# A change to a kernel

A Trainium2 kernel in Tile. Each change is traced through the code before it is run; then its result is given, and at the end why.

## The inputs

From the reference program:

~~~python
D_MODEL = 1024
BATCH = 1
SEQ = 1024
DEPTH = 2
HEAD_DIM = 64
SB_HEADS = 4
MLA_HEADS = 6
MLA_Q_RANK = 256
MLA_KV_RANK = 128
MLA_NOPE = 64
MLA_ROPE = 32
MLA_V = 64
MLA_QK = MLA_NOPE + MLA_ROPE
ROPE_THETA = 10000.0
SW_HEADS = 6
SW_KV_HEADS = 2
WINDOW = 128
REL_BUCKETS = 32
REL_MAX_DIST = 128
BLOCK = 128
D_FF = 2816
CONV_W = 3
EPS = 1e-6
NEG = -1e30
D_MIX = SB_HEADS * HEAD_DIM + MLA_HEADS * MLA_V + SW_HEADS * HEAD_DIM
IN_SPLITS = (SB_HEADS * HEAD_DIM, SB_HEADS * HEAD_DIM, SB_HEADS * HEAD_DIM,
             MLA_Q_RANK, MLA_KV_RANK, MLA_ROPE,
             SW_HEADS * HEAD_DIM, SW_KV_HEADS * HEAD_DIM, SW_KV_HEADS * HEAD_DIM)
D_IN = 3 * SB_HEADS * HEAD_DIM + MLA_Q_RANK + MLA_KV_RANK + MLA_ROPE + (SW_HEADS + 2 * SW_KV_HEADS) * HEAD_DIM
kernel_name = 'hybrid_sb_mla_swa_convffn_block'
~~~

The reference program's inputs, by name, type and shape:

~~~text
x: float32 [1, 1024, 1024]
c: float32 [1, 1024]
positions: int32 [1, 1024]
rel_table: float32 [32, 6]
norm1_g: float32 [2, 1024]
norm2_g: float32 [2, 1024]
w_ada: float32 [2, 1024, 6144]
b_ada: float32 [2, 6144]
w_in: float32 [2, 1024, 1824]
mla_cq_g: float32 [2, 256]
w_uq: float32 [2, 256, 576]
mla_ckv_g: float32 [2, 128]
w_ukv: float32 [2, 128, 768]
mla_qn_g: float32 [2, 96]
mla_kn_g: float32 [2, 96]
sw_qn_g: float32 [2, 64]
sw_kn_g: float32 [2, 64]
sw_sinks: float32 [2, 6]
w_out: float32 [2, 1024, 1024]
w_up: float32 [2, 1024, 5632]
conv_w: float32 [2, 3, 5632]
conv_b: float32 [2, 5632]
w_down: float32 [2, 2816, 1024]
~~~

## The kernel

This version passes the check below. Parts that the changes do not touch are left out, as marked.

~~~python
import math
from contextlib import ExitStack
import numpy as np
import concourse.bass as bass
import concourse.tile as tile
from concourse import bass_utils, mybir
from concourse.masks import make_identity
from concourse._compat import with_exitstack
F32 = mybir.dt.float32
F32R = mybir.dt.float32r
BF16 = mybir.dt.bfloat16
I32 = mybir.dt.int32
AF = mybir.ActivationFunctionType
ALU = mybir.AluOpType
AX = mybir.AxisListType
PSUM = bass.MemoryType.PSUM
DRAM = bass.MemoryType.DRAM
P = 128
S = 1024
D = 1024
NB = S // P
KB = D // P
DEPTH = 2
NF = 22
EPS = 1e-6
NEG = -1e30
G4 = 36
WHL = 8
WRAW = 3
C_N1, C_N2, C_BADA, C_CW, C_CB = 0, 8, 16, 64, 196
C_CQG, C_CKVG, C_QN, C_KN, C_SQ, C_SK = 240, 242, 243, 244, 245, 246
NCOL = 247
R_QR, R_KR, R_SINK = 0, 32, 64
NROW = 70
@with_exitstack
def hybrid_trunk(ctx, tc, x, cT, pos, rel, w_ada, w_sbqk, w_g3, w_g1, w_g2, w_uq, w_ukv,
                 w_out, w_up, w_down, cols, rows, onehot, invf, out, dbg=None):
    nc = tc.nc
    dbg = dbg or {}
    const = ctx.enter_context(tc.tile_pool(name="const", bufs=1))
    sml = ctx.enter_context(tc.tile_pool(name="sml", bufs=2))
    big = ctx.enter_context(tc.tile_pool(name="big", bufs=G4))
    wp = ctx.enter_context(tc.tile_pool(name="wp", bufs=WHL))
    ps = ctx.enter_context(tc.tile_pool(name="ps", bufs=2, space=PSUM))
    dr = ctx.enter_context(tc.tile_pool(name="dr", bufs=1, space=DRAM))
    act, dve, pool, pe = nc.scalar, nc.vector, nc.gpsimd, nc.tensor
    def g4(shape, dt=F32, name="g"):
        return big.tile(shape, dt, tag="g4", name=name)
    def psA(name="pa"):
        return ps.tile([P, S], F32, tag="A", bufs=2, name=name)
    def psB(name="pb"):
        return ps.tile([P, 512], F32, tag="B", bufs=4, name=name)
    def mm(o, lh, rh, start, stop):
        pe.matmul(o, lh, rh, start=start, stop=stop)
    def mm3(o, lh, rh, first, last):
        mm(o, lh[0], rh[0], first, False)
        mm(o, lh[0], rh[1], False, False)
        mm(o, lh[1], rh[0], False, last)
    def f(ap):
        return ap.bitcast(F32)
    ident = const.tile([P, P], F32, name="ident")
    make_identity(nc, ident)
    identb = const.tile([P, P], BF16, name="identb")
    dve.tensor_copy(identb[:], ident[:])
    ones = const.tile([P, P], F32, name="ones")
    dve.memset(ones[:], 1.0 / D)
    one1 = const.tile([P, 1], F32, name="one1")
    dve.memset(one1[:], 1.0)
    eps1 = const.tile([P, 1], F32, name="eps1")
# ... lines 70 to 84 stand in the diff
        nc.sync.dma_start(ct[:], cols[l])
        colt.append(ct)
        rt = const.tile([P, NROW], F32, name=f"row{l}")
        nc.sync.dma_start(rt[:], rows[l:l + 1, :].to_broadcast([P, NROW]))
        rowt.append(rt)
    sil = const.tile([P, KB], F32, name="sil")
    nc.sync.dma_start(sil[:], cT)
    last_silu = [act.activation(sil[:], sil[:], AF.Silu)]
    xT = []
    xin = []
    for b in range(NB):
        t = g4([P, D], name=f"xin{b}")
        nc.sync.dma_start(t[:], x[b * P:(b + 1) * P, :])
        xin.append(t)
    for k in range(KB):
        q = psA(f"xtp{k}")
        for b in range(NB):
            pe.transpose(q[:, b * P:(b + 1) * P], xin[b][:, k * P:(k + 1) * P], ident[:])
        t = g4([P, S], name=f"xT0_{k}")
        (dve.tensor_copy if k % 2 else act.copy)(t[:], q[:])
        xT.append(t)
    posi = const.tile([P, NB], I32, name="posi")
    nc.sync.dma_start(posi[:], pos)
    posf = const.tile([P, NB], F32, name="posf")
# ... lines 109 to 122 left out
    for dst, shift in ((sinT, 0.0), (cosT, 0.25)):
# ... lines 124 to 138 left out
    tz = dr.tile([6, P, 384], F32, name="tz")
# ... lines 140 to 148 left out
    def rstd(v, n, tmp_name):
        r0 = sml.tile([P, n], F32, tag=f"r0{n}", bufs=1, name=f"r0_{tmp_name}")
        t = sml.tile([P, n], F32, tag=f"rt{n}", bufs=1, name=f"rt_{tmp_name}")
        act.activation(t[:], v, AF.Ln)
        act.activation(r0[:], t[:], AF.Exp, scale=-0.5)
        dve.tensor_tensor(t[:], r0[:], r0[:], op=ALU.mult)
        dve.tensor_tensor(t[:], t[:], v, op=ALU.mult)
        dve.tensor_scalar(t[:], t[:], -0.5, 1.5, op0=ALU.mult, op1=ALU.add)
        dve.tensor_tensor(v, t[:], r0[:], op=ALU.mult)
# ... lines 158 to 162 left out
        ins = act.preload_act_table_set("natural_log_exp_and_others")
        after(ins, last_silu)
        last_silu.clear()
        return ins
    def split_w(dram_ap, shape, name, lo_eng=None, hl_pool=None):
        raw = wp.tile(shape, F32, tag="wraw", bufs=WRAW, name=f"{name}_r")
        nc.sync.dma_start(raw[:], dram_ap)
        if hl_pool is None:
            hi = wp.tile(shape, F32R, tag="whl", name=f"{name}_h")
            lo = wp.tile(shape, F32R, tag="whl", name=f"{name}_l")
        else:
            hi = g4(shape, F32R, name=f"{name}_h")
            lo = g4(shape, F32R, name=f"{name}_l")
# ... lines 176 to 181 stand in the diff
    def ada_step(l, g, k):
        raw = wp.tile([P, 1024], F32, tag="wraw", bufs=WRAW, name=f"ada{l}_{g}_{k}")
        nc.sync.dma_start(raw[:], w_ada[l, k * P:(k + 1) * P, g * 1024:(g + 1) * 1024])
        if k == 0:
            acc = ada_acc[g] = g4([P, 1024], name=f"adac{l}_{g}")
            dve.tensor_scalar(acc[:], raw[:], sil[:, 0:1], None, op0=ALU.mult)
        else:
            acc = ada_acc[g]
            dve.scalar_tensor_tensor(acc[:], raw[:], sil[:, k:k + 1], acc[:],
                                     op0=ALU.mult, op1=ALU.add)
        if k == KB - 1:
            for hf in range(2):
                q = psB(f"adat{l}_{g}_{hf}")
                for j in range(4):
                    jj = hf * 4 + j
                    pe.transpose(q[:, j * P:(j + 1) * P], acc[:, jj * P:(jj + 1) * P], ident[:])
                c0 = g * 8 + hf * 4
                m = mods[l][:, c0:c0 + 4]
                dve.tensor_reduce(m, q[:].rearrange("p (a b) -> p a b", b=P), axis=AX.X, op=ALU.add)
                dve.tensor_tensor(m, m, colt[l][:, C_BADA + c0:C_BADA + c0 + 4], op=ALU.add)
                if g in (1, 4):
                    o = (0 if g == 1 else 8) + hf * 4
                    gcol = (C_N1 if g == 1 else C_N2) + hf * 4
                    dve.scalar_tensor_tensor(amod[l][:, o:o + 4], m, 1.0, colt[l][:, gcol:gcol + 4],
                                             op0=ALU.add, op1=ALU.mult)
    def norm_half(l, which, half, table=None):
        sl = slice(half * 512, half * 512 + 512)
        acc = g4([P, 512], name=f"nacc{l}{which}{half}")
        act.activation(acc[:], xT[0][:, sl], AF.Square)
        for k in range(1, KB):
            sq = g4([P, 512], name=f"nsq{k}")
# ... lines 213 to 242 left out
    def hslice(h, half, k, c0=0, n=512):
        return (h[half][0][k // 2][:, k % 2, c0:c0 + n], h[half][1][k // 2][:, k % 2, c0:c0 + n])
    def pv_unit(u, p0, p1, vget, mixrows, name):
        o = psB(f"o_{name}")
        nj = u + 1
        first = True
        for j in range(nj):
            last = j == u
            tp = psB(f"t_{name}_{j}")
            pt = g4([P, 2, 512], F32R, name=f"pt_{name}_{j}")
            if not last:
                order = [(2 * j, 0), (2 * j, 1), (2 * j + 1, 0), (2 * j + 1, 1)]
                c0 = 0
                kbs = (2 * j, 2 * j + 1)
            else:
                order = [None, (2 * j + 1, 1), (2 * j, 0), (2 * j, 1)]
                c0 = P
                kbs = (2 * j + 1, 2 * j)
            for c, e in enumerate(order):
                if e is not None:
                    src = (p0, p1)[e[1]]
                    pe.transpose(tp[:, c * P:(c + 1) * P], src[:, e[0] * P:(e[0] + 1) * P], ident[:])
            if last:
                pool.memset(f(pt[:, :, 0:P]), 0.0)
            act.copy(pt[:, 0, c0:], tp[:, c0:])
            dve.tensor_tensor(pt[:, 1, c0:], tp[:, c0:], f(pt[:, 0, c0:]), op=ALU.subtract)
            for i, kb in enumerate(kbs):
                v = vget(kb)
                for part in range(2):
                    mm(o[:, 0:256], v, pt[:, part, i * 256:(i + 1) * 256], first,
                       last and i == 1 and part == 1)
                    first = False
        combine(o, 256, mixrows(u * 256, 256), name)
    def combine(o, n, targets, name):
        row0 = targets[0][0]
        oth = 64 - row0
        tmp = sml.tile([P, 384], F32, tag="otmp", name=f"otmp_{name}")
        act.copy(tmp[row0:row0 + 64, :n], o[oth:oth + 64, :n])
        for (_, ap, c, cn) in targets:
            dve.tensor_tensor(ap, o[row0:row0 + 64, c:c + cn], tmp[row0:row0 + 64, c:c + cn], op=ALU.add)
    def scores(st, qhl, khl, i, mask):
        L = (i + 1) * P
        qs = tuple(t[:, i * P:(i + 1) * P] for t in qhl)
        for c in range(0, L, 512):
            n = min(512, L - c)
            nn = max(n, 256)
            diag = c + n == L
            mm(st[:, c:c + nn], qs[0], khl[0][:, c:c + nn], True, False)
            mm(st[:, c:c + nn], qs[0], khl[1][:, c:c + nn], False, False)
            mm(st[:, c:c + nn], qs[1], khl[0][:, c:c + nn], False, not diag)
            if diag:
                mm(st[:, L - P:L], identb[:], mask[:], False, True)
# ... lines 295 to 298 left out
    for l in range(DEPTH):
        col, row = colt[l], rowt[l]
# ... lines 301 to 320 left out
        ssl = sml.tile([P, 3, NB], F32, tag="ssl", name="ssl")
        g1t = []
# ... lines 323 to 332 left out
        g2t = []
        ssw = sml.tile([P, 8, NB], F32, tag="ssw", name="ssw")
        def ev2(b, q):
            if b % 2 == 0:
                g2t.append(g4([P, 2, 512], name=f"g2_{b}"))
            t = g2t[b // 2]
            act.copy(t[:, b % 2, :], q[:])
            sq = g4([P, 512], name="g2sq")
            act.activation(sq[:], q[:], AF.Square)
            dve.tensor_reduce(ssw[:, :, b], sq[:].rearrange("p (h d) -> p h d", d=64), axis=AX.X, op=ALU.add)
        token_major(w_g2, 512, ev2, "wg2")
        sbt = []
        for m in range(4):
            wh, wl = split_w(w_sbqk[l, m], [P, KB, P], f"wsb{m}", lo_eng=dve if m % 2 else pool)
            q = psA(f"sbp{m}")
            for half in range(2):
                for k in range(KB):
                    mm3(q[:, half * 512:half * 512 + 512], (wh[:, k, :], wl[:, k, :]),
                        hslice(h, half, k), k == 0, k == KB - 1)
            hi = g4([P, S], F32R, name=f"sbh{m}")
            lo = g4([P, S], F32R, name=f"sbl{m}")
            sc = 0.125 if m < 2 else 1.0
# ... lines 355 to 491 stand in the diff
            pool.tensor_tensor(ct[:, :, 16:32], cosT[:], gb, op=ALU.mult)
            pool.tensor_tensor(st[:, :, 0:16], sinT[:], gb, op=ALU.mult)
# ... lines 494 to 619 stand in the diff
        for k in range(KB):
            t = g4([P, S], name=f"x1_{l}_{k}")
            nc.sync.dma_start(t[:], xsp[k])
# ... lines 623 to 633 stand in the diff
        gate2 = mods[l][:, 40:48]
        h = []
        for half in range(2):
            sl = slice(half * 512, half * 512 + 512)
            for m in range(KB):
                q = psB(f"wo{m}_{half}")
                for k in range(KB):
                    mm3(q[:], (wo[m][0][:, k, :], wo[m][1][:, k, :]),
                        tuple(t[:, sl] for t in mhl[k]), k == 0, k == KB - 1)
                dve.scalar_tensor_tensor(xT[m][:, sl], q[:], gate1[:, m:m + 1], xT[m][:, sl],
                                         op0=ALU.mult, op1=ALU.add)
        for half in range(2):
            h.append(norm_half(l, 2, half))
        if dbg.get("stop") == "wout":
            break
        ada1 = [(g, k) for g in range(6) for k in range(KB)] if l + 1 < DEPTH else []
        pend = None
        def down(item):
            fi, (ah, al), (wh, wl) = item
            for half in range(2):
                sl = slice(half * 512, half * 512 + 512)
                for m in range(KB):
                    q = psB(f"dn{fi}_{half}_{m}")
                    ms = slice(m * P, (m + 1) * P)
# ... lines 658 to 660 left out
        for fi in range(NF):
            cv = []
            for gv in range(2):
                mb = gv * NF + fi
                wh, wl = split_w(w_up[l, mb], [P, KB, P], f"wu{fi}_{gv}")
# ... lines 666 to 709 left out
    sp = np.cumsum([0, 256, 256, 256, 256, 128, 32, 384, 128, 128])
    part = [w_in[:, :, sp[i]:sp[i + 1]] for i in range(9)]
# ... lines 712 to 717 left out
    swq = part[6].reshape(DEPTH, D, 2, 3, 64).transpose(0, 1, 3, 2, 4).reshape(DEPTH, D, 384)
# ... lines 719 to 753 left out
def kernel(**inputs):
# ... lines 755 to 758 left out
    for n in _ORDER:
        a = lay[n]
        arrays[f"in_{n}_dram"] = a
        args.append(nc.dram_tensor(f"in_{n}_dram", a.shape, mybir.dt.from_np(a.dtype), kind="ExternalInput").ap())
# ... lines 763 to 767 left out
~~~

## The check

Each version is built for the chip and then run in the instruction-level simulator with its race detector on. The run must end, and the outputs must be finite and agree with the reference within bounds. A version can fail by a data race, a semaphore race, a deadlock, NaN or inf, wrong values, a read of memory that it has not written, or a refusal by the build. The simulator fills memory that was never written with NaN and refuses most reads of bytes that still belong to an earlier tile. Tile gives a tile its slot at its first write; tiles of one tag take their slots in the order in which the code first writes them, while other ready work may be reordered; a deadlock over slots is found when the kernel is built.

## Change 1, to the kernel above

~~~diff
--- before.py
+++ after.py
@@ -70,15 +70,14 @@
     dve.memset(eps1[:], EPS)
     maskf = g4([P, P], name="maskf")
     masks = []
-    for strict in (True, False):
+    for n, (step, base, cm) in enumerate(((-1, -1, 1), (-1, 0, 1), (1, 0, -1))):
         dve.memset(maskf[:], 0.0)
-        pool.affine_select(out=maskf[:], in_=maskf[:], pattern=[[-1, P]],
-                           compare_op=ALU.is_ge, fill=NEG,
-                           base=-1 if strict else 0, channel_multiplier=1)
-        mb = const.tile([P, P], BF16, name=f"mask{int(strict)}")
+        pool.affine_select(out=maskf[:], in_=maskf[:], pattern=[[step, P]],
+                           compare_op=ALU.is_ge, fill=NEG, base=base, channel_multiplier=cm)
+        mb = const.tile([P, P], BF16, name=f"mask{n}")
         dve.tensor_copy(mb[:], maskf[:])
         masks.append(mb)
-    mask_strict, mask_causal = masks
+    mask_strict, mask_causal, mask_causalT = masks
     colt, rowt = [], []
     for l in range(DEPTH):
         ct = const.tile([P, NCOL], F32, name=f"col{l}")
@@ -176,6 +175,14 @@
         act.copy(hi[:], raw[:])
         (lo_eng or pool).tensor_tensor(lo[:], raw[:], f(hi[:]), op=ALU.subtract)
         return hi, lo
+    def weave(main, fill):
+        done = 0
+        for i, step in enumerate(main):
+            step()
+            want = (i + 1) * len(fill) // len(main)
+            while done < want:
+                fill[done]()
+                done += 1
     mods = [const.tile([P, 48], F32, name=f"mods{l}") for l in range(DEPTH)]
     amod = [const.tile([P, 16], F32, name=f"amod{l}") for l in range(DEPTH)]
     ada_acc = {}
@@ -355,137 +362,101 @@
             act.activation(hi[:], q[:], AF.Copy, scale=sc)
             dve.scalar_tensor_tensor(lo[:], q[:], sc, f(hi[:]), op0=ALU.mult, op1=ALU.subtract)
             sbt.append((hi, lo))
-        vst = []
+        vsb, vsw = [], []
         def ev3(b, q):
-            t = g4([P, 6, P], F32R, name=f"vst{b}")
+            if b % 2 == 0:
+                vsb.append(g4([P, 2, 4, P], F32R, name=f"vsb{b}"))
+            if b % 4 == 0:
+                vsw.append(g4([P, 4, 2, P], F32R, name=f"vsw{b}"))
             qq = q[:, :384].rearrange("p (h d) -> p h d", d=64)
-            act.copy(t[:, :, 0:64], qq)
-            dve.tensor_tensor(t[:, :, 64:128], qq, f(t[:, :, 0:64]), op=ALU.subtract)
-            vst.append(t)
+            for t, src in ((vsb[b // 2][:, b % 2], qq[:, 0:4]), (vsw[b // 4][:, b % 4], qq[:, 4:6])):
+                act.copy(t[:, :, 0:64], src)
+                dve.tensor_tensor(t[:, :, 64:128], src, f(t[:, :, 0:64]), op=ALU.subtract)
         token_major(w_g3, 384, ev3, "wg3")
         if l == 0:
             while ada0:
                 ada_step(0, *ada0.pop(0))
         if dbg.get("stop") == "proj":
             break
+        v = ssw[:]
+        dve.tensor_scalar(v, v, 1.0 / 64, EPS, op0=ALU.mult, op1=ALU.add)
+        rstd(v.rearrange("p a b -> p (a b)"), 64, f"sw{l}")
+        dve.tensor_scalar(ssw[:, 0:6, :], ssw[:, 0:6, :], 0.125, None, op0=ALU.mult)
+        dve.tensor_scalar(ssl[:, 0, :], ssl[:, 0, :], 1.0 / 256, EPS, op0=ALU.mult, op1=ALU.add)
+        dve.tensor_scalar(ssl[:, 1, :], ssl[:, 1, :], 1.0 / 128, EPS, op0=ALU.mult, op1=ALU.add)
+        rstd(ssl[:, 0:2, :].rearrange("p a b -> p (a b)"), 16, f"lat{l}")
         mix = {}
+        mixhl = {}
+        def split_mix(fb):
+            hi = g4([P, S], F32R, name=f"mixh{fb}")
+            lo = g4([P, S], F32R, name=f"mixl{fb}")
+            act.copy(hi[:], mix[fb][:])
+            pool.tensor_tensor(lo[:], mix[fb][:], f(hi[:]), op=ALU.subtract)
+            mixhl[fb] = (hi, lo)
         def mixrows(fb, row0):
             if fb not in mix:
                 mix[fb] = g4([P, S], name=f"mix{fb}")
             t = mix[fb]
             return lambda c0, n: [(row0, t[row0:row0 + 64, c0:c0 + n], 0, n)]
-        for hd in range(4):
+        swq = [(wp.tile([P, S], F32R, tag="whl", name=f"swqh{r}"), wp.tile([P, S], F32R, tag="whl", name=f"swql{r}"))
+               for r in range(3)]
+        swk = (wp.tile([P, S], F32R, tag="whl", name="swkh"), wp.tile([P, S], F32R, tag="whl", name="swkl"))
+        def sw_operand(r, hf):
+            dst = swq[r] if r < 3 else swk
+            gc = col[:, C_SQ:C_SQ + 1] if r < 3 else col[:, C_SK:C_SK + 1]
+            if r == 3:
+                for b in range(hf * 4, hf * 4 + 4):
+                    kv = g2t[b // 2][:, b % 2, 384:512].rearrange("p (g d) -> p g d", d=64)
+                    pool.tensor_tensor(kv, kv, ssw[:, 6:8, b].unsqueeze(2).to_broadcast([P, 2, 64]), op=ALU.mult)
+            q = psB(f"swt{r}_{hf}")
+            for j in range(4):
+                b = hf * 4 + j
+                pe.transpose(q[:, j * P:(j + 1) * P], g2t[b // 2][:, b % 2, r * P:(r + 1) * P], ident[:])
+            sl = slice(hf * 512, hf * 512 + 512)
+            act.activation(dst[0][:, sl], q[:], AF.Copy, scale=gc)
+            dve.scalar_tensor_tensor(dst[1][:, sl], q[:], gc, f(dst[0][:, sl]), op0=ALU.mult, op1=ALU.subtract)
+        sb_p = {}
+        def sb_front(hd, u):
             r0 = (hd % 2) * 64
             qhl = tuple(t[r0:r0 + 64, :] for t in sbt[hd // 2])
             khl = tuple(t[r0:r0 + 64, :] for t in sbt[2 + hd // 2])
-            for u in range(4):
-                pr = []
-                for i in (2 * u, 2 * u + 1):
-                    L = (i + 1) * P
-                    st = psA(f"sb{hd}_{i}")
-                    scores(st, qhl, khl, i, mask_strict)
-                    a = g4([P, S], name=f"sba{hd}_{i}")
-                    act.activation(a[:, :L], st[:, :L], AF.Abs)
-                    act.activation(a[:, :L], a[:, :L], AF.Exp, scale=-1.0)
-                    act.activation(a[:, :L], a[:, :L], AF.Ln, bias=one1[:])
-                    dve.scalar_tensor_tensor(a[:, :L], st[:, :L], 0.0, a[:, :L], op0=ALU.max, op1=ALU.add)
-                    w = g4([P, S], name=f"sbw{hd}_{i}")
-                    dve.tensor_tensor_scan(w[:, L - 1::-1] if L == S else w[:, 0:L][:, ::-1],
-                                           one1[:].to_broadcast([P, L]), a[:, 0:L][:, ::-1], 0.0,
-                                           op0=ALU.mult, op1=ALU.add)
-                    dve.tensor_tensor(w[:, :L], st[:, :L], w[:, :L], op=ALU.subtract)
-                    act.activation(w[:, :L], w[:, :L], AF.Exp)
-                    pr.append(w)
-                pv_unit(u, pr[0], pr[1], lambda kb: vst[kb][:, hd, :], mixrows(hd // 2, r0), f"sb{hd}_{u}")
+            pr = []
+            for i in (2 * u, 2 * u + 1):
+                L = (i + 1) * P
+                st = psA(f"sb{hd}_{i}")
+                scores(st, qhl, khl, i, mask_strict)
+                w = g4([P, S], name=f"sbw{hd}_{i}")
+                a = g4([P, S], name=f"sba{hd}_{i}")
+                act.activation(a[:, :L], st[:, :L], AF.Sigmoid, scale=-1.0)
+                act.activation(w[:, :L], st[:, :L], AF.Sigmoid)
+                dve.tensor_tensor_scan(a[:, 0:L][:, ::-1], a[:, 0:L][:, ::-1],
+                                       one1[:].to_broadcast([P, L]), 1.0, op0=ALU.mult, op1=ALU.mult)
+                pool.tensor_tensor(w[:, :L - 1], w[:, :L - 1], a[:, 1:L], op=ALU.mult)
+                pr.append(w)
+            sb_p[hd, u] = pr
+        def sb_back(hd, u):
+            pr = sb_p.pop((hd, u))
+            pv_unit(u, pr[0], pr[1], lambda kb: vsb[kb // 2][:, kb % 2, hd, :],
+                    mixrows(hd // 2, (hd % 2) * 64), f"sb{hd}_{u}")
+            if u == 3 and hd % 2:
+                split_mix(hd // 2)
+        units = [(hd, u) for hd in range(4) for u in range(4)]
+        steps = [lambda: sb_front(*units[0])]
+        for n, un in enumerate(units):
+            if n + 1 < len(units):
+                steps.append(lambda n=n: sb_front(*units[n + 1]))
+            steps.append(lambda un=un: sb_back(*un))
+        weave(steps, [lambda r=r, hf=hf: sw_operand(r, hf) for r in range(4) for hf in range(2)])
         if dbg.get("stop") == "sb":
             break
-        bias = []
-        for g in range(2):
-            t = g4([P, 3, 256], name=f"bias{g}")
-            for r in range(3):
-                hh = g * 3 + r
-                base = tz[hh]
-                src = bass.AP(base.tensor, base.offset + 127, [[383, P], [1, 256]])
-                nc.sync.dma_start(t[:, r, :], src)
-            bias.append(t)
-        v = ssw[:]
-        dve.tensor_scalar(v, v, 1.0 / 64, EPS, op0=ALU.mult, op1=ALU.add)
-        rstd(v.rearrange("p a b -> p (a b)"), 64, f"sw{l}")
-        dve.tensor_scalar(ssw[:, 0:6, :], ssw[:, 0:6, :], 0.125, None, op0=ALU.mult)
-        swq = [(wp.tile([P, S], F32R, tag="whl", name=f"swqh{r}"), wp.tile([P, S], F32R, tag="whl", name=f"swql{r}"))
-               for r in range(3)]
-        swk = (wp.tile([P, S], F32R, tag="whl", name="swkh"), wp.tile([P, S], F32R, tag="whl", name="swkl"))
-        for b in range(NB):
-            t = g2t[b // 2]
-            kv = t[:, b % 2, 384:512].rearrange("p (g d) -> p g d", d=64)
-            dve.tensor_tensor(kv, kv, ssw[:, 6:8, b].unsqueeze(2).to_broadcast([P, 2, 64]), op=ALU.mult)
-        for r in range(4):
-            dst = swq[r] if r < 3 else swk
-            gc = col[:, C_SQ:C_SQ + 1] if r < 3 else col[:, C_SK:C_SK + 1]
-            for hf in range(2):
-                q = psB(f"swt{r}_{hf}")
-                for j in range(4):
-                    b = hf * 4 + j
-                    pe.transpose(q[:, j * P:(j + 1) * P], g2t[b // 2][:, b % 2, r * P:(r + 1) * P], ident[:])
-                sl = slice(hf * 512, hf * 512 + 512)
-                act.activation(dst[0][:, sl], q[:], AF.Copy, scale=gc)
-                dve.scalar_tensor_tensor(dst[1][:, sl], q[:], gc, f(dst[0][:, sl]), op0=ALU.mult, op1=ALU.subtract)
-        for fb in (5, 6, 7):
-            mix[fb] = g4([P, S], name=f"mix{fb}")
-        for n in range(NB):
-            k0 = max(n - 1, 0) * P
-            W = 256 if n else P
-            bo = 0 if n else P
-            for g in range(2):
-                rs = slice(g * 64, g * 64 + 64)
-                st = psA(f"sw{n}_{g}")
-                s = g4([P, 3, 256], name=f"sws{n}_{g}")
-                for r in range(3):
-                    mm3(st[:, r * 256:r * 256 + 256],
-                        tuple(t[rs, n * P:(n + 1) * P] for t in swq[r]),
-                        tuple(t[rs, k0:k0 + 256] for t in swk), True, True)
-                for r in range(3):
-                    dve.scalar_tensor_tensor(s[:, r, :W], st[:, r * 256:r * 256 + W], ssw[:, 2 * r + g, n:n + 1],
-                                             bias[g][:, r, bo:bo + W], op0=ALU.mult, op1=ALU.add)
-                sk = row[:, R_SINK + 3 * g:R_SINK + 3 * g + 3]
-                m = sml.tile([P, 3], F32, tag="swm", bufs=4, name="swm")
-                e = sml.tile([P, 3], F32, tag="swe", bufs=4, name="swe")
-                sm = sml.tile([P, 3], F32, tag="sws", bufs=4, name="swsum")
-                dve.tensor_reduce(m[:], s[:, :, :W], axis=AX.X, op=ALU.max)
-                dve.tensor_tensor(m[:], m[:], sk, op=ALU.max)
-                dve.tensor_tensor(e[:], sk, m[:], op=ALU.subtract)
-                dve.tensor_scalar(m[:], m[:], -1.0, None, op0=ALU.mult)
-                act.activation(e[:], e[:], AF.Exp)
-                for r in range(3):
-                    act.activation(s[:, r, :W], s[:, r, :W], AF.Exp, bias=m[:, r:r + 1], accum_out=sm[:, r:r + 1])
-                dve.tensor_tensor(sm[:], sm[:], e[:], op=ALU.add)
-                dve.reciprocal(sm[:], sm[:])
-                for r in range(3):
-                    dve.tensor_scalar(s[:, r, :W], s[:, r, :W], sm[:, r:r + 1], None, op0=ALU.mult)
-                o = psB(f"swo{n}_{g}")
-                nk = W // P
-                for kx in range(nk):
-                    tp = psB(f"swt{n}_{g}_{kx}")
-                    for r in range(3):
-                        pe.transpose(tp[:, r * P:(r + 1) * P], s[:, r, kx * P:(kx + 1) * P], ident[:])
-                    pt = g4([P, 2, 384], F32R, name="swpt")
-                    act.copy(pt[:, 0, :], tp[:, :384])
-                    dve.tensor_tensor(pt[:, 1, :], tp[:, :384], f(pt[:, 0, :]), op=ALU.subtract)
-                    vv = vst[k0 // P + kx][:, 4 + g, :]
-                    for part in range(2):
-                        mm(o[:, :384], vv, pt[:, part, :], kx == 0 and part == 0, kx == nk - 1 and part == 1)
-                combine(o, 384, [(g * 64, mix[5 + r][rs, n * P:(n + 1) * P], r * P, P) for r in range(3)],
-                        f"sw{n}_{g}")
-        if dbg.get("stop") == "sw":
-            break
-        dve.tensor_scalar(ssl[:, 0, :], ssl[:, 0, :], 1.0 / 256, EPS, op0=ALU.mult, op1=ALU.add)
-        dve.tensor_scalar(ssl[:, 1, :], ssl[:, 1, :], 1.0 / 128, EPS, op0=ALU.mult, op1=ALU.add)
-        rstd(ssl[:, 0:2, :].rearrange("p a b -> p (a b)"), 16, f"lat{l}")
         rtab = []
         rt4 = g4([P, 4, NB, 32], name="ropetab")
-        for c0 in (R_QR, R_KR):
-            ct = rt4[:, len(rtab) * 2]
-            st = rt4[:, len(rtab) * 2 + 1]
+        kr2 = g4([P, 2, NB, 32], name="kr2")
+        krr, krt = kr2[:, 0], kr2[:, 1]
+        lat = [(g4([P, S], F32R, name=f"lath{fb}"), g4([P, S], F32R, name=f"latl{fb}")) for fb in range(3)]
+        wl = {}
+        def rope_tables(n, c0):
+            ct, st = rt4[:, n * 2], rt4[:, n * 2 + 1]
             ga = row[:, c0:c0 + 16].unsqueeze(1).to_broadcast([P, NB, 16])
             gb = row[:, c0 + 16:c0 + 32].unsqueeze(1).to_broadcast([P, NB, 16])
             pool.tensor_tensor(ct[:, :, 0:16], cosT[:], ga, op=ALU.mult)
@@ -494,126 +465,286 @@
             pool.tensor_scalar(st[:, :, 0:16], st[:, :, 0:16], -1.0, None, op0=ALU.mult)
             pool.tensor_tensor(st[:, :, 16:32], sinT[:], ga, op=ALU.mult)
             rtab.append((ct, st))
-        kr2 = g4([P, 2, NB, 32], name="kr2")
-        krr, krt = kr2[:, 0], kr2[:, 1]
-        ct, st = rtab[1]
-        for b2 in range(4):
+        def rope_key(b2):
+            ct, st = rtab[1]
             kr = g1t[b2][:, :, 384:416]
             bs = slice(b2 * 2, b2 * 2 + 2)
             pool.tensor_tensor(krr[:, bs, :], kr, ct[:, bs, :], op=ALU.mult)
             pool.tensor_tensor(krt[:, bs, 0:16], kr[:, :, 16:32], st[:, bs, 0:16], op=ALU.mult)
             pool.tensor_tensor(krt[:, bs, 16:32], kr[:, :, 0:16], st[:, bs, 16:32], op=ALU.mult)
             pool.tensor_tensor(krr[:, bs, :], krr[:, bs, :], krt[:, bs, :], op=ALU.add)
-        for b in range(NB):
+        def lat_scale(b):
             t = g1t[b // 2]
             dve.tensor_scalar(t[:, b % 2, 0:256], t[:, b % 2, 0:256], ssl[:, 0, b:b + 1], None, op0=ALU.mult)
             dve.tensor_scalar(t[:, b % 2, 256:384], t[:, b % 2, 256:384], ssl[:, 1, b:b + 1], None, op0=ALU.mult)
-        lat = []
-        for fb in range(3):
-            hi = g4([P, S], F32R, name=f"lath{fb}")
-            lo = g4([P, S], F32R, name=f"latl{fb}")
+        def lat_transpose(fb, hf):
+            hi, lo = lat[fb]
             gc = col[:, C_CQG + fb:C_CQG + fb + 1]
-            for hf in range(2):
-                q = psB(f"latt{fb}_{hf}")
+            q = psB(f"latt{fb}_{hf}")
+            for j in range(4):
+                b = hf * 4 + j
+                pe.transpose(q[:, j * P:(j + 1) * P], g1t[b // 2][:, b % 2, fb * P:(fb + 1) * P], ident[:])
+            sl = slice(hf * 512, hf * 512 + 512)
+            act.activation(hi[:, sl], q[:], AF.Copy, scale=gc)
+            dve.scalar_tensor_tensor(lo[:, sl], q[:], gc, f(hi[:, sl]), op0=ALU.mult, op1=ALU.subtract)
+        def lat_w(k):
+            if k < 2:
+                wl[k] = split_w(w_uq[l, k * P:(k + 1) * P, :], [P, 576], f"wuq{k}", hl_pool=True)
+            else:
+                wl[k] = split_w(w_ukv[l], [P, 768], "wukv", hl_pool=True)
+        prep = [lambda: rope_tables(0, R_QR), lambda: rope_tables(1, R_KR)]
+        prep += [lambda b2=b2: rope_key(b2) for b2 in range(4)]
+        prep += [lambda b=b: lat_scale(b) for b in range(NB)]
+        prep += [lambda fb=fb, hf=hf: lat_transpose(fb, hf) for hf in range(2) for fb in range(3)]
+        prep += [lambda k=k: lat_w(k) for k in range(3)]
+        bias = []
+        for g in range(2):
+            t = g4([P, 3, 256], name=f"bias{g}")
+            for r in range(3):
+                base = tz[g * 3 + r]
+                nc.sync.dma_start(t[:, r, :], bass.AP(base.tensor, base.offset + 127, [[383, P], [1, 256]]))
+            bias.append(t)
+        for fb in (5, 6, 7):
+            mix[fb] = g4([P, S], name=f"mix{fb}")
+        sw_p = {}
+        def sw_front(n, g):
+            k0 = max(n - 1, 0) * P
+            W = 256 if n else P
+            bo = 0 if n else P
+            rs = slice(g * 64, g * 64 + 64)
+            st = psA(f"sw{n}_{g}")
+            s = sw_p[n, g] = g4([P, 3, 256], name=f"sws{n}_{g}")
+            for r in range(3):
+                mm3(st[:, r * 256:r * 256 + 256],
+                    tuple(t[rs, n * P:(n + 1) * P] for t in swq[r]),
+                    tuple(t[rs, k0:k0 + 256] for t in swk), True, True)
+            for r in range(3):
+                dve.scalar_tensor_tensor(s[:, r, :W], st[:, r * 256:r * 256 + W], ssw[:, 2 * r + g, n:n + 1],
+                                         bias[g][:, r, bo:bo + W], op0=ALU.mult, op1=ALU.add)
+            sk = row[:, R_SINK + 3 * g:R_SINK + 3 * g + 3]
+            m = sml.tile([P, 3], F32, tag="swm", bufs=4, name="swm")
+            e = sml.tile([P, 3], F32, tag="swe", bufs=4, name="swe")
+            sm = sml.tile([P, 3], F32, tag="sws", bufs=4, name="swsum")
+            dve.tensor_reduce(m[:], s[:, :, :W], axis=AX.X, op=ALU.max)
+            dve.tensor_tensor(m[:], m[:], sk, op=ALU.max)
+            dve.tensor_tensor(e[:], sk, m[:], op=ALU.subtract)
+            dve.tensor_scalar(m[:], m[:], -1.0, None, op0=ALU.mult)
+            act.activation(e[:], e[:], AF.Exp)
+            for r in range(3):
+                act.activation(s[:, r, :W], s[:, r, :W], AF.Exp, bias=m[:, r:r + 1], accum_out=sm[:, r:r + 1])
+            dve.tensor_tensor(sm[:], sm[:], e[:], op=ALU.add)
+            dve.reciprocal(sm[:], sm[:])
+            for r in range(3):
+                pool.tensor_scalar(s[:, r, :W], s[:, r, :W], sm[:, r:r + 1], None, op0=ALU.mult)
+        def sw_back(n, g):
+            k0 = max(n - 1, 0) * P
+            nk = 2 if n else 1
+            rs = slice(g * 64, g * 64 + 64)
+            s = sw_p.pop((n, g))
+            o = psB(f"swo{n}_{g}")
+            for kx in range(nk):
+                tp = psB(f"swt{n}_{g}_{kx}")
+                for r in range(3):
+                    pe.transpose(tp[:, r * P:(r + 1) * P], s[:, r, kx * P:(kx + 1) * P], ident[:])
+                pt = g4([P, 2, 384], F32R, name="swpt")
+                act.copy(pt[:, 0, :], tp[:, :384])
+                dve.tensor_tensor(pt[:, 1, :], tp[:, :384], f(pt[:, 0, :]), op=ALU.subtract)
+                kb = k0 // P + kx
+                vv = vsw[kb // 4][:, kb % 4, g, :]
+                for part in range(2):
+                    mm(o[:, :384], vv, pt[:, part, :], kx == 0 and part == 0, kx == nk - 1 and part == 1)
+            combine(o, 384, [(g * 64, mix[5 + r][rs, n * P:(n + 1) * P], r * P, P) for r in range(3)],
+                    f"sw{n}_{g}")
+        units = [(n, g) for n in range(NB) for g in range(2)]
+        steps = [lambda: sw_front(*units[0])]
+        for n, un in enumerate(units):
+            if n + 1 < len(units):
+                steps.append(lambda n=n: sw_front(*units[n + 1]))
+            steps.append(lambda un=un: sw_back(*un))
+        weave(steps, prep)
+        if dbg.get("stop") == "sw":
+            break
+        qt, kt, vt, ssm = {}, {}, {}, {}
+        def up_proj(g, b):
+            if b == 0:
+                ssm[g] = sml.tile([P, NB, 6], F32, tag="ssm", name="ssm")
+            if b % 3 == 0:
+                qt[g, b // 3] = g4([P, 3, 3, 98], name=f"q{g}_{b}")
+                kt[g, b // 3] = g4([P, 3, 3, 98], name=f"k{g}_{b}")
+                pool.memset(kt[g, b // 3][:, :, :, 96:98], 1.0)
+            if b % 2 == 0:
+                t = vt[g, b // 2] = g4([P, 2, 4, P], F32R, name=f"v{g}_{b}")
+                pool.memset(f(t[:, :, 3, :]), 1.0)
+            bs = slice(b * P, (b + 1) * P)
+            q = psB(f"mq{b}_{g}")
+            cs = slice(g * 288, g * 288 + 288)
+            for k in range(2):
+                mm3(q[:, :288], tuple(t[:, bs] for t in lat[k]), tuple(t[:, cs] for t in wl[k]), k == 0, k == 1)
+            q3 = q[:, :288].rearrange("p (h d) -> p h d", d=96)
+            act.copy(qt[g, b // 3][:, b % 3, :, 0:96], q3)
+            sq = sml.tile([P, 3, 96], F32, tag="msq", name="msq")
+            act.activation(sq[:], q3, AF.Square)
+            dve.tensor_reduce(ssm[g][:, b, 0:3], sq[:], axis=AX.X, op=ALU.add)
+            kv = psB(f"mkv{b}_{g}")
+            cs = slice(g * 384, g * 384 + 384)
+            mm3(kv[:, :384], tuple(t[:, bs] for t in lat[2]), tuple(t[:, cs] for t in wl[2]), True, True)
+            kv3 = kv[:, :384].rearrange("p (h d) -> p h d", d=P)
+            dve.tensor_copy(kt[g, b // 3][:, b % 3, :, 0:64], kv3[:, :, 0:64])
+            sq = sml.tile([P, 3, 64], F32, tag="msq", name="msk")
+            act.activation(sq[:], kv3[:, :, 0:64], AF.Square)
+            dve.tensor_reduce(ssm[g][:, b, 3:6], sq[:], axis=AX.X, op=ALU.add)
+            vd = vt[g, b // 2][:, b % 2, 0:3, :]
+            act.copy(vd[:, :, 0:64], kv3[:, :, 64:128])
+            dve.tensor_tensor(vd[:, :, 64:128], kv3[:, :, 64:128], f(vd[:, :, 0:64]), op=ALU.subtract)
+        def qk_rstd(g):
+            v = ssm[g]
+            dve.tensor_tensor(v[:, :, 3:6], v[:, :, 3:6], ssl[:, 2, :].unsqueeze(2).to_broadcast([P, NB, 3]), op=ALU.add)
+            dve.tensor_scalar(v[:], v[:], 1.0 / 96, EPS, op0=ALU.mult, op1=ALU.add)
+            rstd(v[:].rearrange("p a b -> p (a b)"), 48, f"ml{l}{g}")
+            dve.tensor_scalar(v[:, :, 0:3], v[:, :, 0:3], 96.0 ** -0.5, None, op0=ALU.mult)
+        def qk_apply(g, b3):
+            ct, st = rtab[0]
+            nb = 3 if b3 < 2 else 2
+            bs = slice(b3 * 3, b3 * 3 + nb)
+            t = kt[g, b3]
+            R = ssm[g][:, bs, 3:6]
+            dve.tensor_tensor(t[:, :nb, :, 0:64], t[:, :nb, :, 0:64],
+                              R.unsqueeze(3).to_broadcast([P, nb, 3, 64]), op=ALU.mult)
+            pool.tensor_tensor(t[:, :nb, :, 64:96], krr[:, bs, :].unsqueeze(2).to_broadcast([P, nb, 3, 32]),
+                               R.unsqueeze(3).to_broadcast([P, nb, 3, 32]), op=ALU.mult)
+            t = qt[g, b3]
+            R = ssm[g][:, bs, 0:3]
+            dve.tensor_tensor(t[:, :nb, :, 0:96], t[:, :nb, :, 0:96],
+                              R.unsqueeze(3).to_broadcast([P, nb, 3, 96]), op=ALU.mult)
+            tmp = sml.tile([P, 3, 3, 32], F32, tag="msq", name="qrt")
+            pool.tensor_tensor(tmp[:, :nb, :, 0:16], t[:, :nb, :, 80:96],
+                               st[:, bs, 0:16].unsqueeze(2).to_broadcast([P, nb, 3, 16]), op=ALU.mult)
+            pool.tensor_tensor(tmp[:, :nb, :, 16:32], t[:, :nb, :, 64:80],
+                               st[:, bs, 16:32].unsqueeze(2).to_broadcast([P, nb, 3, 16]), op=ALU.mult)
+            pool.tensor_tensor(t[:, :nb, :, 64:96], t[:, :nb, :, 64:96],
+                               ct[:, bs, :].unsqueeze(2).to_broadcast([P, nb, 3, 32]), op=ALU.mult)
+            pool.tensor_tensor(t[:, :nb, :, 64:96], t[:, :nb, :, 64:96], tmp[:, :nb], op=ALU.add)
+        def group_prep(g):
+            return ([lambda b=b: up_proj(g, b) for b in range(NB)] + [lambda: qk_rstd(g)] +
+                    [lambda b3=b3: qk_apply(g, b3) for b3 in range(3)])
+        ops, mxs = {}, {}
+        def operand(hd, qk, hf):
+            g, r = hd // 3, hd % 3
+            src, gcol, nr = ((qt, C_QN, 96), (kt, C_KN, 97))[qk]
+            if hf == 0:
+                ops[hd, qk] = (wp.tile([97, S], F32R, tag="whl", name=f"mh{hd}"),
+                               wp.tile([96, S], F32R, tag="whl", name=f"ml{hd}"))
+            hi, lo = ops[hd, qk]
+            q = psB(f"mt{hd}_{hf}")
+            for j in range(4):
+                b = hf * 4 + j
+                pe.transpose(q[0:nr, j * P:(j + 1) * P], src[g, b // 3][:, b % 3, r, 0:nr], ident[:])
+            sl = slice(hf * 512, hf * 512 + 512)
+            act.activation(hi[0:nr, sl], q[0:nr, :], AF.Copy, scale=col[0:nr, gcol:gcol + 1])
+            dve.scalar_tensor_tensor(lo[:, sl], q[0:96, :], col[0:96, gcol:gcol + 1], f(hi[0:96, sl]),
+                                     op0=ALU.mult, op1=ALU.subtract)
+        def row_max(hd, i):
+            qh, kh = ops[hd, 0][0], ops[hd, 1][0]
+            if i == 0:
+                mxs[hd] = sml.tile([P, NB], F32, tag="mx", name="mx")
+            L = (i + 1) * P
+            sp = psA(f"mm{hd}_{i}")
+            for c in range(0, L, 512):
+                n = min(512, L - c)
+                nn = max(n, 256)
+                diag = c + n == L
+                mm(sp[:, c:c + nn], qh[0:96, i * P:(i + 1) * P], kh[0:96, c:c + nn], True, not diag)
+                if diag:
+                    mm(sp[:, L - P:L], identb[:], mask_causal[:], False, True)
+            dve.tensor_reduce(mxs[hd][:, i:i + 1], sp[:, :L], axis=AX.X, op=ALU.max)
+        def max_row(hd, hf):
+            qh = ops[hd, 0][0]
+            q = psB(f"mr{hd}_{hf}")
+            for j in range(4):
+                i = hf * 4 + j
+                pe.transpose(q[0:1, j * P:(j + 1) * P], mxs[hd][:, i:i + 1], ident[:])
+            act.activation(qh[96:97, hf * 512:hf * 512 + 512], q[0:1, :], AF.Copy, scale=-1.0)
+        def head_front(hd):
+            return ([lambda qk=qk, hf=hf: operand(hd, qk, hf) for hf in range(2) for qk in range(2)] +
+                    [lambda i=i: row_max(hd, i) for i in range(NB)] +
+                    [lambda hf=hf: max_row(hd, hf) for hf in range(2)])
+        mo, mixtm, mpt = {}, {}, {}
+        def pv_front(hd, hf, j):
+            (qh, ql), (kh, kl) = ops[hd, 0], ops[hd, 1]
+            i0 = max(j - 4 * hf, 0)
+            c0 = min(i0 * P, 256)
+            sp = psB(f"ms{hd}_{hf}_{j}")
+            qs = slice(hf * 512 + c0, hf * 512 + 512)
+            ks = slice(j * P, (j + 1) * P)
+            diag = j >= 4 * hf
+            mm(sp[:, c0:], kh[:, ks], qh[:, qs], True, False)
+            mm(sp[:, c0:], kh[0:96, ks], ql[:, qs], False, False)
+            mm(sp[:, c0:], kl[:, ks], qh[0:96, qs], False, not diag)
+            if diag:
+                mm(sp[:, i0 * P:i0 * P + P], identb[:], mask_causalT[:], False, True)
+            v0 = i0 * P
+            pf = sml.tile([P, 512], F32, tag="pf", bufs=2, name="pf")
+            pt = mpt[hd, hf, j] = g4([P, 2, 512], F32R, name="mpt")
+            act.activation(pf[:, v0:], sp[:, v0:], AF.Exp)
+            dve.tensor_copy(pt[:, 0, v0:], pf[:, v0:])
+            pool.tensor_tensor(pt[:, 1, v0:], pf[:, v0:], f(pt[:, 0, v0:]), op=ALU.subtract)
+        def pv_back(hd, hf, j):
+            g, r = hd // 3, hd % 3
+            if j == 0:
+                mo[hd, hf] = psA(f"mo{hd}_{hf}")
+            o = mo[hd, hf]
+            pt = mpt.pop((hd, hf, j))
+            vt2 = vt[g, j // 2]
+            off = (j % 2) * 512 + r * P
+            vv = bass.AP(vt2.tensor, vt2.offset + off, [list(vt2.ap[0]), [3 * P - r * P, 2], [1, P]])
+            for i in range(max(j - 4 * hf, 0), 4):
+                for part in range(2):
+                    mm(o[:, i * 256:(i + 1) * 256], pt[:, part, i * P:(i + 1) * P], vv,
+                       j == 0 and part == 0 and i % 2 == 0,
+                       j == 4 * hf + i and part == 1 and i % 2 == 1)
+        def pv_out(hd, hf):
+            if hd % 2 == 0 and hf == 0:
+                mixtm[hd // 2] = g4([P, 4, 2, P], name=f"mixtm{hd}")
+            mt = mixtm[hd // 2]
+            o4 = mo.pop((hd, hf))[:].rearrange("p (a b) -> p a b", b=256)
+            rs = sml.tile([P, 4], F32, tag="rs4", bufs=2, name="rs4")
+            dve.reciprocal(rs[:], o4[:, :, 128])
+            tmp = sml.tile([P, 4, 64], F32, tag="otmp", name="otm")
+            act.copy(tmp[:], o4[:, :, 64:128])
+            dve.tensor_tensor(tmp[:], o4[:, :, 0:64], tmp[:], op=ALU.add)
+            dve.tensor_tensor(mt[:, :, hf, (hd % 2) * 64:(hd % 2) * 64 + 64], tmp[:],
+                              rs[:].unsqueeze(2).to_broadcast([P, 4, 64]), op=ALU.mult)
+            if hd % 2:
+                fb = 2 + hd // 2
+                if hf == 0:
+                    mixhl[fb] = (g4([P, S], F32R, name=f"mixh{fb}"), g4([P, S], F32R, name=f"mixl{fb}"))
+                hi, lo = mixhl[fb]
+                q = psB(f"mxt{fb}_{hf}")
                 for j in range(4):
-                    b = hf * 4 + j
-                    pe.transpose(q[:, j * P:(j + 1) * P], g1t[b // 2][:, b % 2, fb * P:(fb + 1) * P], ident[:])
+                    pe.transpose(q[:, j * P:(j + 1) * P], mt[:, j, hf, :], ident[:])
                 sl = slice(hf * 512, hf * 512 + 512)
-                act.activation(hi[:, sl], q[:], AF.Copy, scale=gc)
-                dve.scalar_tensor_tensor(lo[:, sl], q[:], gc, f(hi[:, sl]), op0=ALU.mult, op1=ALU.subtract)
-            lat.append((hi, lo))
-        wuq = [split_w(w_uq[l, k * P:(k + 1) * P, :], [P, 576], f"wuq{k}", lo_eng=dve) for k in range(2)]
-        wukv = split_w(w_ukv[l], [P, 768], "wukv", lo_eng=dve)
-        ssm = sml.tile([P, NB, 12], F32, tag="ssm", name="ssm")
-        qt = [[None] * 3 for _ in range(2)]
-        kt = [[None] * 3 for _ in range(2)]
-        vt = [[None] * 4 for _ in range(2)]
-        for b in range(NB):
-            for g in range(2):
-                if b % 3 == 0:
-                    qt[g][b // 3] = g4([P, 3, 3, 96], name=f"q{g}_{b}")
-                    kt[g][b // 3] = g4([P, 3, 3, 96], name=f"k{g}_{b}")
-                if b % 2 == 0:
-                    vt[g][b // 2] = g4([P, 2, 3, P], F32R, name=f"v{g}_{b}")
-                bs = slice(b * P, (b + 1) * P)
-                q = psB(f"mq{b}_{g}")
-                cs = slice(g * 288, g * 288 + 288)
-                for k in range(2):
-                    mm3(q[:, :288], tuple(t[:, bs] for t in lat[k]), tuple(t[:, cs] for t in wuq[k]), k == 0, k == 1)
-                q3 = q[:, :288].rearrange("p (h d) -> p h d", d=96)
-                act.copy(qt[g][b // 3][:, b % 3, :, :], q3)
-                sq = sml.tile([P, 3, 96], F32, tag="msq", name="msq")
-                act.activation(sq[:], q3, AF.Square)
-                dve.tensor_reduce(ssm[:, b, 3 * g:3 * g + 3], sq[:], axis=AX.X, op=ALU.add)
-                kv = psB(f"mkv{b}_{g}")
-                cs = slice(g * 384, g * 384 + 384)
-                mm3(kv[:, :384], tuple(t[:, bs] for t in lat[2]), tuple(t[:, cs] for t in wukv), True, True)
-                kv3 = kv[:, :384].rearrange("p (h d) -> p h d", d=P)
-                dve.tensor_copy(kt[g][b // 3][:, b % 3, :, 0:64], kv3[:, :, 0:64])
-                sq = sml.tile([P, 3, 64], F32, tag="msq", name="msk")
-                act.activation(sq[:], kv3[:, :, 0:64], AF.Square)
-                dve.tensor_reduce(ssm[:, b, 6 + 3 * g:9 + 3 * g], sq[:], axis=AX.X, op=ALU.add)
-                vd = vt[g][b // 2][:, b % 2, :, :]
-                act.copy(vd[:, :, 0:64], kv3[:, :, 64:128])
-                dve.tensor_tensor(vd[:, :, 64:128], kv3[:, :, 64:128], f(vd[:, :, 0:64]), op=ALU.subtract)
-        dve.tensor_tensor(ssm[:, :, 6:12], ssm[:, :, 6:12], ssl[:, 2, :].unsqueeze(2).to_broadcast([P, NB, 6]), op=ALU.add)
-        dve.tensor_scalar(ssm[:], ssm[:], 1.0 / 96, EPS, op0=ALU.mult, op1=ALU.add)
-        rstd(ssm[:].rearrange("p a b -> p (a b)"), 96, f"ml{l}")
-        dve.tensor_scalar(ssm[:, :, 0:6], ssm[:, :, 0:6], 96.0 ** -0.5, None, op0=ALU.mult)
-        ct, st = rtab[0]
-        for g in range(2):
-            for b3 in range(3):
-                nb = 3 if b3 < 2 else 2
-                bs = slice(b3 * 3, b3 * 3 + nb)
-                t = kt[g][b3]
-                R = ssm[:, bs, 6 + 3 * g:9 + 3 * g]
-                dve.tensor_tensor(t[:, :nb, :, 0:64], t[:, :nb, :, 0:64],
-                                  R.unsqueeze(3).to_broadcast([P, nb, 3, 64]), op=ALU.mult)
-                pool.tensor_tensor(t[:, :nb, :, 64:96], krr[:, bs, :].unsqueeze(2).to_broadcast([P, nb, 3, 32]),
-                                   R.unsqueeze(3).to_broadcast([P, nb, 3, 32]), op=ALU.mult)
-                t = qt[g][b3]
-                tmp = sml.tile([P, 3, 3, 32], F32, tag="qrt", bufs=1, name="qrt")
-                pool.tensor_tensor(tmp[:, :nb, :, 0:16], t[:, :nb, :, 80:96],
-                                   st[:, bs, 0:16].unsqueeze(2).to_broadcast([P, nb, 3, 16]), op=ALU.mult)
-                pool.tensor_tensor(tmp[:, :nb, :, 16:32], t[:, :nb, :, 64:80],
-                                   st[:, bs, 16:32].unsqueeze(2).to_broadcast([P, nb, 3, 16]), op=ALU.mult)
-                pool.tensor_tensor(t[:, :nb, :, 64:96], t[:, :nb, :, 64:96],
-                                   ct[:, bs, :].unsqueeze(2).to_broadcast([P, nb, 3, 32]), op=ALU.mult)
-                pool.tensor_tensor(t[:, :nb, :, 64:96], t[:, :nb, :, 64:96], tmp[:, :nb], op=ALU.add)
+                act.copy(hi[:, sl], q[:])
+                dve.tensor_tensor(lo[:, sl], q[:], f(hi[:, sl]), op=ALU.subtract)
+        def head_back(hd):
+            seq = [(hf, j) for hf in range(2) for j in range(4 * hf + 4)]
+            st = [lambda: pv_front(hd, *seq[0])]
+            for n, (hf, j) in enumerate(seq):
+                if n + 1 < len(seq):
+                    st.append(lambda n=n: pv_front(hd, *seq[n + 1]))
+                st.append(lambda hf=hf, j=j: pv_back(hd, hf, j))
+                if j == 4 * hf + 3:
+                    st.append(lambda hf=hf: pv_out(hd, hf))
+            return st
+        for fb in (5, 6, 7):
+            split_mix(fb)
+        for step in group_prep(0) + head_front(0):
+            step()
+        prep = group_prep(1)
         for hd in range(6):
-            g, r = hd // 3, hd % 3
-            ops = []
-            for src, gcol in ((qt, C_QN), (kt, C_KN)):
-                hi = wp.tile([96, S], F32R, tag="whl", name=f"mh{hd}")
-                lo = wp.tile([96, S], F32R, tag="whl", name=f"ml{hd}")
-                gc = col[0:96, gcol:gcol + 1]
-                for hf in range(2):
-                    q = psB(f"mt{hd}_{hf}")
-                    for j in range(4):
-                        b = hf * 4 + j
-                        pe.transpose(q[0:96, j * P:(j + 1) * P], src[g][b // 3][:, b % 3, r, :], ident[:])
-                    sl = slice(hf * 512, hf * 512 + 512)
-                    act.activation(hi[:, sl], q[0:96, :], AF.Copy, scale=gc)
-                    dve.scalar_tensor_tensor(lo[:, sl], q[0:96, :], gc, f(hi[:, sl]), op0=ALU.mult, op1=ALU.subtract)
-                ops.append((hi, lo))
-            for u in range(4):
-                pr = []
-                for i in (2 * u, 2 * u + 1):
-                    L = (i + 1) * P
-                    sp = psA(f"ml{hd}_{i}")
-                    scores(sp, tuple(t[:] for t in ops[0]), tuple(t[:] for t in ops[1]), i, mask_causal)
-                    m = sml.tile([P, 1], F32, tag="mm", bufs=4, name="mm")
-                    sm = sml.tile([P, 1], F32, tag="ms", bufs=4, name="ms")
-                    sc = ssm[:, i, hd:hd + 1]
-                    dve.tensor_reduce(m[:], sp[:, :L], axis=AX.X, op=ALU.max)
-                    dve.scalar_tensor_tensor(m[:], m[:], -1.0, sc, op0=ALU.mult, op1=ALU.mult)
-                    p = g4([P, S], name=f"mp{hd}_{i}")
-                    act.activation(p[:, :L], sp[:, :L], AF.Exp, scale=sc, bias=m[:], accum_out=sm[:])
-                    dve.reciprocal(sm[:], sm[:])
-                    dve.tensor_scalar(p[:, :L], p[:, :L], sm[:], None, op0=ALU.mult)
-                    pr.append(p)
-                pv_unit(u, pr[0], pr[1], lambda kb: vt[g][kb // 2][:, kb % 2, r, :],
-                        mixrows(2 + hd // 2, (hd % 2) * 64), f"ml{hd}_{u}")
+            fill = head_front(hd + 1) if hd < 5 else []
+            if hd < 2:
+                fill = fill + prep[hd * 6:hd * 6 + 6]
+            weave(head_back(hd), fill)
         if dbg.get("stop") == "mla":
             break
         xT = []
@@ -623,11 +754,9 @@
             xT.append(t)
         mhl = []
         for fb in range(KB):
-            hi = g4([P, S], F32R, name=f"mixh{fb}")
-            lo = g4([P, S], F32R, name=f"mixl{fb}")
-            act.copy(hi[:], mix[fb][:])
-            (pool if fb % 2 else dve).tensor_tensor(lo[:], mix[fb][:], f(hi[:]), op=ALU.subtract)
-            mhl.append((hi, lo))
+            if fb not in mixhl:
+                split_mix(fb)
+            mhl.append(mixhl[fb])
         wo = [split_w(w_out[l, m], [P, KB, P], f"wo{m}", lo_eng=dve if m % 2 else pool,
                       hl_pool=True if m >= WHL // 2 else None) for m in range(KB)]
         gate1 = mods[l][:, 16:24]
~~~

### Trace

1. Diff, in order.
 - Masks: a third BF16 [P,P] const mask, `mask_causalT`; `maskf` reused.
 - `weave`: emits filler steps among main steps; build-time order only.
 - `vst` becomes `vsb` (4 tiles) and `vsw` (2), tag g4.
 - `ssw` and `ssl` rstd move ahead of the heads; `split_mix` adds `mixhl`, g4.
 - SB: sigmoids and a product scan; fronts run one unit ahead; tags A, B, g4, whl.
 - SW: the same split; latent preparation woven in; `wl` moves from whl to g4.
 - MLA: groups, 98-wide q/k, a ones block in v, transposed scores, row maximum in row 96, `mixtm`, `pf`; tags A, B, g4, whl.
 - `mhl` comes from `mixhl`.

2. Masks. Pattern (1, 0, -1) keeps column − partition ≥ 0, with columns as queries and partitions as keys. That is causal for transposed scores. Each `tensor_copy` to `mb` reads `maskf` before the next memset, a dependency Tile tracks. Closed.

3. Does `ev3` fit g4? `hslice` shows `h` indexed by `k // 2` with parts [:, k % 2, 512], so 4 hi and 4 lo per half, 16 tiles. With `g1t` 4, `g2t` 4, `sbt` 8 this is 32. For b = 0..3 the new code adds 2 + 1 = 35, and in layer 0 the accumulator of `ada_step` makes 36; after that half 0 of `h` can go. `vsb` is 2·4·128·4 = 4096 bytes, as is `vsw`. It fits.

4. SB values. a = sigmoid(−s), w = sigmoid(s); the reversed scan makes a[j] the product over k ≥ j, and `w[:, :L - 1]` times `a[:, 1:L]` gives sigmoid(s_j) times the product over k > j. The removed form was exp(s_j minus the sum of softplus over k ≥ j), the same quantity. At a masked column w = 0 and a = 1, so the unmultiplied last column, masked by the strict diagonal, is 0. Output and input of the scan are the same pattern element by element. The pool multiply is SBUF only, legal for GpSimd. Closed.

5. SB slots: 22 base (`sbt` 8, `vsb` 4, `vsw` 2, `g1t` 4, `g2t` 4), up to two mix or split sets, 4 w, 2 a, 1 pt: about 33 at hd 1. After hd 1, `sbt[0]` and `sbt[2]` go. No excess.

6. SW slots: `vsw` 2, `g1t` 4, `mixhl` 0 and 1 → 4, `rt4` 1, `kr2` 1, `lat` 6, `wl` 6, `bias` 2, mix 5..7 → 3, `sws` 2, `swpt` 1 or 2: 34 at most. Fits in 36.

7. PV arithmetic. `vv` starts at (j%2)·512 + r·128 with second block at (j%2)·512 + 384, the ones block: 256 moving columns. o[:, i*256...] puts i = 0, 1 in one bank and 2, 3 in the next. For j = 0, i = 0 has start; i = 1 has none, and finds its bits clear, so it overwrites. The Trainium skill's PSUM page allows this: first_mm only on the first matmul in that bank, later groups on disjoint columns. Stops fall at i = 1 and 3, the last write of each bank. Closed.

8. Row 96. `kt[..., 96:98]` is memset to 1 before `operand` transposes 97 columns; `max_row` writes `qh[96:97]` before `pv_front` reads 97 rows, since all filler ends before the next head. The column constant at row 96 comes from left-out host lines, but any finite value gives a shift constant per query, which cancels in the reciprocal. Closed.

9. whl: head hd holds 4 tiles, head hd+1 another 4: exactly 8. Head 2's operands need head 0's scores finished. psA: `mo` and one `mm` tile share 2 slots. Neither alone blocks.

10. g4 in MLA. Held after `split_mix(5..7)`: `mixhl` for 0, 1, 5, 6, 7 = 10 (until the output projection); `rt4` and `kr2` = 2 (until `qk_apply(1, ·)`); `lat` = 6 and `wl` = 6 (until `up_proj(1, 7)`). Sum 24. `group_prep(0)`: 3 `qt`, 3 `kt`, 4 `vt` = 10, sum 34. `qt` and `kt` of group 0 are read by `operand(2, ...)`; `vt` by head 2's `pv_back`.

11. head_back(0) has 12 fronts, 12 backs, 2 outs = 26 steps. `pv_out(0, 0)`, step 10, first writes `mixtm[0]`, needed until head 1 ends: 35. One slot remains for `mpt`. Fronts run one ahead and ask for two; is that already a hang? `pv_back` takes no g4 slot, and other ready work may pass the blocked copy, so the older `mpt` is freed. It only slows.

12. Filler for hd = 0: `head_front(1)` has 4 + 8 + 2 = 14 steps, then `prep[0:6]`, 20 in all. want = (i+1)·20//26 first reaches 15 at i + 1 = 20. So after step 20 (`pv_back` of the ninth tile) `up_proj(1, 0)` is emitted. It first writes `kt[1,0]` (memset), `vt[1,0]` (memset), then `qt[1,0]`. With 35 held, at most one of these gets a slot: `kt` makes 36 and `vt` has none. The demand is 35 + 3 = 38, and 42 by b = 5.

13. Can anything free a slot? Each of the 36 is held for a later reader, `kt[1,0]` for group 1's own `qk_apply` and the other 35 as follows:
 - `lat`, `wl`, `rt4`, `kr2` wait for group 1's preparation itself.
 - `mixhl` waits for the output.
 - `mixtm[0]` waits for head 1, whose `mpt` tiles come after `vt[1,0]` in tag order.
 - `vt` of group 0 waits for head 2, likewise.
 - `qt`/`kt` of group 0 wait for `operand(2, ...)`, emitted in hd = 1's filler.

14. Could `operand(2, ...)` run early past the block? Its psB tiles come after those of `up_proj(1, 0..5)`. `mq0_1` is emptied by `act.copy` into `qt[1,0]`, and `mkv0_1` partly into `vt[1,0]`; both are blocked, so they keep two of four B slots. The later mq/mkv tiles also empty into group 1 tiles without slots, so the four B slots fill and head 2's transposes never get one. The cycle closes: g4 waits for head 2, head 2 waits for B, B waits for g4.

15. Space: `pf` adds 4096 bytes and a mask 256, against removed `qrt`, `mm`, `ms` and smaller `ssm`/rstd tiles. The total cannot be formed with left-out allocations, so it stays a minor risk.

16. Weighing: values, PSUM flags and row 96 close. The slot shortage in steps 10–14 depends on no timing, only on code order and G4 = 36, and is found at build. The forecast is a deadlock over g4 slots, when group 1's projections are woven into head 0.

Verdict before the run: it deadlocks (chance of passing: 6 in 100).

### Result

The version deadlocked.

~~~text
DeadlockException: Deadlock detected!
Tile wo3_r_5982 (needed by I-5983, InstDMACopy from kernel.py::168) is waiting for a slot of tag 'wraw' of pool 'wp' (bufs=3); all of that tag's slots are held by wo0_r_5964, wo1_r_5970, wo2_r_5976.
Tile ms0_1_7_4369 (needed by I-4370, InstMatmult from kernel.py::54) is waiting for a slot of tag 'B' of pool 'ps' (bufs=4); all of that tag's slots are held by mkv0_1_4322, mkv1_1_4353, mq0_1_4311, mq1_1_4342.
Tile v1_0_4309 (needed by I-4310, InstMemset from kernel.py::577) is waiting for a slot of tag 'g4' of pool 'big' (bufs=36); all of that tag's slots are held by k0_0_3759, k0_3_3829, k0_6_3897, k1_0_4307, kr2_2779, lath0_2780, lath1_2782, lath2_2784, latl0_2781, latl1_2783, latl2_2785, mixh0_2283, mixh1_2763, mixh5_3745, mixh6_3749, mixh7_3753, mixl0_2284, mixl1_2764, mixl5_3746, mixl6_3750, mixl7_3754, mixtm0_4170, q0_0_3758, q0_3_3828, q0_6_3896, ropetab_2778, v0_0_3761, v0_2_3805, v0_4_3852, v0_6_3899, wukv_h_3741, wukv_l_3742, wuq0_h_3681, wuq0_l_3682, wuq1_h_3711, wuq1_l_3712.
If the tiles on a line above must be live at the same time, raise bufs= for their tag or give some of them another tag.
  line 893, in kernel: with tile.TileContext(nc) as tc:
~~~

## Trying a fix

Steps 10 to 14 found this: `v1_0` is the tile step 12 left without a slot; the 36 `g4` holders are step 12's 35 plus `k1_0`. The four `mkv`/`mq` holders of B close step 14's cycle. The blocked `wo3_r` follows from it.

~~~diff
--- before.py
+++ after.py
@@ -490,7 +490,7 @@
         def lat_w(k):
             if k < 2:
-                wl[k] = split_w(w_uq[l, k * P:(k + 1) * P, :], [P, 576], f"wuq{k}", hl_pool=True)
+                wl[k] = split_w(w_uq[l, k * P:(k + 1) * P, :], [P, 576], f"wuq{k}")
             else:
-                wl[k] = split_w(w_ukv[l], [P, 768], "wukv", hl_pool=True)
+                wl[k] = split_w(w_ukv[l], [P, 768], "wukv")
         prep = [lambda: rope_tables(0, R_QR), lambda: rope_tables(1, R_KR)]
         prep += [lambda b2=b2: rope_key(b2) for b2 in range(4)]
@@ -736,9 +736,12 @@
                     st.append(lambda hf=hf: pv_out(hd, hf))
             return st
+        prep = group_prep(1)
+        for step in group_prep(0) + prep[:NB]:
+            step()
+        prep = prep[NB:]
         for fb in (5, 6, 7):
             split_mix(fb)
-        for step in group_prep(0) + head_front(0):
+        for step in head_front(0):
             step()
-        prep = group_prep(1)
         for hd in range(6):
             fill = head_front(hd + 1) if hd < 5 else []
~~~

With `wl` in `whl`, both projections need 4 `mixhl`, 3 `mix`, 2 rope, 6 `lat` and 20 group tiles: 35 of 36. Then `lat` goes; head 0 holds 33 beside `mpt`. In `whl`, six weight tiles follow `swq`/`swk` and precede the heads' operands, within 8. Group 1's normalisation and rope stay woven into head 0. No bytes are added, but total space and the new attention code's values remain unrun risks. Chance of passing: 70 in 100.

The patched version passed the check.

The run bears out the slot count: with `wl` in `whl` and both projections before the heads, the check passes; it was not run on a chip. The patch cures the fault. It gives up the weaving of group 1's `up_proj` into heads 0 and 1; its `qk_rstd` and `qk_apply` are now woven into head 0. Neither edit was tested alone. The try's "stay woven into head 0" is wrong: change 1 had these steps at `prep[8:12]`, which `prep[hd * 6:hd * 6 + 6]` gave to head 1.

## Why change 1 failed

The deciding rule is Tile's, stated in the check: tiles of one tag are first written in code order, so no later tile of that tag passes one that lacks a slot. Before the change both groups were projected before head 0, with five unsplit mix tiles and the latent weights in `whl`: 5 + 2 + 6 + 20 = 33 of 36.

On a chip. The build stops while the instructions are being ordered, so no program exists and nothing reaches a chip.

The trace in hindsight. Steps 10 to 14 decided it; their counts of 24, 34 and 35 hold.

Miscounted: step 6, "34 at most"; its own terms 2+4+4+1+1+6+6+2+3+2 and two `swpt` give 33, which still fits in 36.

Step 14 fills the four `B` slots correctly; the first tile that then waits for one is head 0's `ms0_1_7`, ahead of head 2's transposes.

Too wide: step 8's "any finite value". The shift cancels only while `AF.Exp` neither overflows nor leaves a row sum of zero, so the size of the constant matters too.

Steps resting on left-out lines: 3 (when `h` is released inside `token_major`), 8 (the constant at row 96) and 15 (the space total). The patched version keeps `ev3`, the row 96 scheme and `pf`, so for the check those doubts close.

To carry over. When work that first writes new tiles is moved ahead of the last readers of older tiles of the same tag, add up the tag's live tiles at each new first write, including tiles split early for a late reader. A shortage alone only waits; it is a deadlock when no holder can be released without work that itself waits for the missing slot, so check also which PSUM slots the blocked evacuations keep.
